# Per-quarter residual-add counting with quarter-wise squares for the norms, and unchained overflow-slot picks in the MoE routing tables

A Trainium2 kernel in raw Bass, reviewed for correctness before it was run.

## The reference

~~~python
import math
import jax, jax.numpy as jnp
from jax import lax
import numpy as np
D_MODEL = 1024
BATCH = 1
SEQ = 256
DEPTH = 2
DIFF_HEADS = 4
DIFF_QK_DIM = 64
DIFF_V_DIM = 2 * DIFF_QK_DIM
DIFF_WIDTH = DIFF_HEADS * DIFF_V_DIM
MLA_HEADS = 8
MLA_NOPE_DIM = 64
MLA_ROPE_DIM = 32
MLA_V_DIM = 64
MLA_Q_RANK = 384
MLA_KV_RANK = 256
MLA_WIDTH = MLA_HEADS * MLA_V_DIM
MIX_WIDTH = DIFF_WIDTH + MLA_WIDTH
ROPE_THETA = 10000.0
IN_DQ = DIFF_HEADS * 2 * DIFF_QK_DIM
IN_DK = DIFF_HEADS * 2 * DIFF_QK_DIM
IN_DV = DIFF_WIDTH
IN_MQ = MLA_Q_RANK
IN_MKV = MLA_KV_RANK + MLA_ROPE_DIM
IN_WIDTH = IN_DQ + IN_DK + IN_DV + IN_MQ + IN_MKV
N_BUCKETS = 32
MAX_EXACT = 16
MAX_DISTANCE = 128
D_FF = 2816
N_EXPERTS = 8
TOP_K = 2
Q_BLOCK = 128
NORM_EPS = 1e-6
ADA_CHUNKS = 6
kernel_name = 'hybrid_diffattn_mla_moe_adaln'
def rms_norm(x, g):
    xf = x.astype(jnp.float32)
    y = xf * lax.rsqrt(jnp.mean(xf * xf, axis=-1, keepdims=True) + NORM_EPS)
    return (y * g.astype(jnp.float32)).astype(x.dtype)
def rel_bucket(dist):
    n = jnp.maximum(dist, 0)
    nf = jnp.maximum(n, 1).astype(jnp.float32)
    large = MAX_EXACT + (jnp.log(nf / MAX_EXACT) / math.log(MAX_DISTANCE / MAX_EXACT)
                         * (N_BUCKETS - MAX_EXACT)).astype(jnp.int32)
    large = jnp.minimum(large, N_BUCKETS - 1)
    return jnp.where(n < MAX_EXACT, n, large)
def rope(x, positions):
    half = MLA_ROPE_DIM // 2
    inv_freq = ROPE_THETA ** (-jnp.arange(half, dtype=jnp.float32) / half)
    ang = positions.astype(jnp.float32)[..., None] * inv_freq
    ang = ang.reshape(ang.shape[:2] + (1,) * (x.ndim - 3) + (half,))
    cos = jnp.cos(ang).astype(x.dtype)
    sin = jnp.sin(ang).astype(x.dtype)
    x1, x2 = x[..., :half], x[..., half:]
    return jnp.concatenate([x1 * cos - x2 * sin, x2 * cos + x1 * sin], axis=-1)
def diff_attention(q, k, v, lam, positions, rel_bias):
    s = q.shape[1]
    scale = DIFF_QK_DIM ** -0.5
    outs = []
    for i in range(s // Q_BLOCK):
        q0, q1 = i * Q_BLOCK, (i + 1) * Q_BLOCK
        qb, kp, vp = q[:, q0:q1], k[:, :q1], v[:, :q1]
        dist = positions[:, q0:q1, None] - positions[:, None, :q1]
        bias = jnp.transpose(rel_bias[rel_bucket(dist)], (0, 3, 1, 2)).astype(jnp.float32)
        causal = jnp.arange(q0, q1)[:, None] >= jnp.arange(q1)[None, :]
        logits = jnp.einsum('bqhmd,bkhmd->bhmqk', qb, kp).astype(jnp.float32) * scale + bias[:, :, None]
        logits = jnp.where(causal, logits, -jnp.inf)
        p = jax.nn.softmax(logits, axis=-1)
        a = p[:, :, 0] - lam * p[:, :, 1]
        outs.append(jnp.einsum('bhqk,bkhd->bqhd', a.astype(v.dtype), vp))
    return jnp.concatenate(outs, axis=1)
def mla_attention(q_nope, q_rope, k_nope, k_rope, v):
    s = q_nope.shape[1]
    scale = (MLA_NOPE_DIM + MLA_ROPE_DIM) ** -0.5
    outs = []
    for i in range(s // Q_BLOCK):
        q0, q1 = i * Q_BLOCK, (i + 1) * Q_BLOCK
        causal = jnp.arange(q0, q1)[:, None] >= jnp.arange(q1)[None, :]
        logits = (jnp.einsum('bqhd,bkhd->bhqk', q_nope[:, q0:q1], k_nope[:, :q1])
                  + jnp.einsum('bqhr,bkr->bhqk', q_rope[:, q0:q1], k_rope[:, :q1])).astype(jnp.float32) * scale
        logits = jnp.where(causal, logits, -jnp.inf)
        p = jax.nn.softmax(logits, axis=-1)
        outs.append(jnp.einsum('bhqk,bkhd->bqhd', p.astype(v.dtype), v[:, :q1]))
    return jnp.concatenate(outs, axis=1)
def token_mixer(h, positions, layer, w_in, diff_lambda, diff_subln_g, rel_bias,
                mla_q_norm, w_uq, mla_kv_norm, w_ukv, w_o):
    b, s, _ = h.shape
    proj = h @ w_in
    cuts = [IN_DQ, IN_DQ + IN_DK, IN_DQ + IN_DK + IN_DV, IN_DQ + IN_DK + IN_DV + IN_MQ]
    dq, dk, dv, mq, mkv = jnp.split(proj, cuts, axis=-1)
    lam_init = 0.8 - 0.6 * math.exp(-0.3 * layer)
    lv = diff_lambda.astype(jnp.float32)
    lam = jnp.exp(jnp.sum(lv[0] * lv[1])) - jnp.exp(jnp.sum(lv[2] * lv[3])) + lam_init
    o_diff = diff_attention(dq.reshape(b, s, DIFF_HEADS, 2, DIFF_QK_DIM),
                            dk.reshape(b, s, DIFF_HEADS, 2, DIFF_QK_DIM),
                            dv.reshape(b, s, DIFF_HEADS, DIFF_V_DIM),
                            lam, positions, rel_bias)
    o_diff = (rms_norm(o_diff, diff_subln_g) * (1.0 - lam_init)).reshape(b, s, DIFF_WIDTH)
    q = (rms_norm(mq, mla_q_norm) @ w_uq).reshape(b, s, MLA_HEADS, MLA_NOPE_DIM + MLA_ROPE_DIM)
    q_nope = q[..., :MLA_NOPE_DIM]
    q_rope = rope(q[..., MLA_NOPE_DIM:], positions)
    kv = (rms_norm(mkv[..., :MLA_KV_RANK], mla_kv_norm) @ w_ukv).reshape(b, s, MLA_HEADS, MLA_NOPE_DIM + MLA_V_DIM)
    k_nope, v = kv[..., :MLA_NOPE_DIM], kv[..., MLA_NOPE_DIM:]
    k_rope = rope(mkv[..., MLA_KV_RANK:], positions)
    o_mla = mla_attention(q_nope, q_rope, k_nope, k_rope, v).reshape(b, s, MLA_WIDTH)
    return jnp.concatenate([o_diff, o_mla], axis=-1) @ w_o
def swiglu(h, w1, w3, w2):
    return (jax.nn.silu(h @ w1) * (h @ w3)) @ w2
def moe_ffn(h, w_router, w1, w3, w2):
    logits = (h @ w_router).astype(jnp.float32)
    top_v, top_i = lax.top_k(logits, TOP_K)
    top_w = jax.nn.softmax(top_v, axis=-1)
    gates = jnp.sum(jax.nn.one_hot(top_i, N_EXPERTS, dtype=jnp.float32) * top_w[..., None], axis=-2)
    y = jnp.zeros_like(h)
    for e in range(N_EXPERTS):
        y = y + gates[..., e:e + 1].astype(h.dtype) * swiglu(h, w1[e], w3[e], w2[e])
    return y
def setup_inputs(seed: int = 0) -> dict:
    key = jax.random.key(seed)
    ks = jax.random.split(key, 32)
    n_dense = (DEPTH + 1) // 2
    n_moe = DEPTH // 2
    f32 = jnp.float32
    def nrm(k, shape, scale):
        return jax.random.normal(k, shape, f32) * scale
    def gain(k, shape):
        return 1.0 + 0.01 * jax.random.normal(k, shape, f32)
    x = jax.random.normal(ks[0], (BATCH, SEQ, D_MODEL), f32)
    c = jax.random.normal(ks[1], (BATCH, D_MODEL), f32)
    offsets = jax.random.randint(ks[2], (BATCH, 1), 0, 4096, dtype=jnp.int32)
    positions = offsets + jnp.arange(SEQ, dtype=jnp.int32)[None, :]
    return {
        'x': x,
        'c': c,
        'positions': positions,
        'w_ada': nrm(ks[3], (DEPTH, D_MODEL, ADA_CHUNKS * D_MODEL), 0.1 * D_MODEL ** -0.5),
        'b_ada': nrm(ks[4], (DEPTH, ADA_CHUNKS * D_MODEL), 0.01),
        'g_attn': gain(ks[5], (DEPTH, D_MODEL)),
        'w_in': nrm(ks[6], (DEPTH, D_MODEL, IN_WIDTH), D_MODEL ** -0.5),
        'diff_lambda': nrm(ks[7], (DEPTH, 4, DIFF_QK_DIM), 0.1),
        'diff_subln_g': gain(ks[8], (DEPTH, DIFF_V_DIM)),
        'rel_bias': nrm(ks[9], (N_BUCKETS, DIFF_HEADS), 0.5),
        'mla_q_norm': gain(ks[10], (DEPTH, MLA_Q_RANK)),
        'w_uq': nrm(ks[11], (DEPTH, MLA_Q_RANK, MLA_HEADS * (MLA_NOPE_DIM + MLA_ROPE_DIM)), MLA_Q_RANK ** -0.5),
        'mla_kv_norm': gain(ks[12], (DEPTH, MLA_KV_RANK)),
        'w_ukv': nrm(ks[13], (DEPTH, MLA_KV_RANK, MLA_HEADS * (MLA_NOPE_DIM + MLA_V_DIM)), MLA_KV_RANK ** -0.5),
        'w_o': nrm(ks[14], (DEPTH, MIX_WIDTH, D_MODEL), MIX_WIDTH ** -0.5),
        'g_ffn': gain(ks[15], (DEPTH, D_MODEL)),
        'ffn_w1': nrm(ks[16], (n_dense, D_MODEL, D_FF), D_MODEL ** -0.5),
        'ffn_w3': nrm(ks[17], (n_dense, D_MODEL, D_FF), D_MODEL ** -0.5),
        'ffn_w2': nrm(ks[18], (n_dense, D_FF, D_MODEL), D_FF ** -0.5),
        'moe_router': nrm(ks[19], (n_moe, D_MODEL, N_EXPERTS), D_MODEL ** -0.5),
        'moe_w1': nrm(ks[20], (n_moe, N_EXPERTS, D_MODEL, D_FF), D_MODEL ** -0.5),
        'moe_w3': nrm(ks[21], (n_moe, N_EXPERTS, D_MODEL, D_FF), D_MODEL ** -0.5),
        'moe_w2': nrm(ks[22], (n_moe, N_EXPERTS, D_FF, D_MODEL), D_FF ** -0.5),
        'g_final': gain(ks[23], (D_MODEL,)),
    }
def reference(x, c, positions, w_ada, b_ada, g_attn, w_in, diff_lambda, diff_subln_g, rel_bias,
              mla_q_norm, w_uq, mla_kv_norm, w_ukv, w_o, g_ffn, ffn_w1, ffn_w3, ffn_w2,
              moe_router, moe_w1, moe_w3, moe_w2, g_final):
    cond = jax.nn.silu(c)
    for l in range(DEPTH):
        mod = cond @ w_ada[l] + b_ada[l]
        sh_a, sc_a, gt_a, sh_f, sc_f, gt_f = jnp.split(mod[:, None, :], ADA_CHUNKS, axis=-1)
        h = rms_norm(x, g_attn[l]) * (1.0 + sc_a) + sh_a
        x = x + (1.0 + gt_a) * token_mixer(h, positions, l, w_in[l], diff_lambda[l], diff_subln_g[l],
                                           rel_bias, mla_q_norm[l], w_uq[l], mla_kv_norm[l],
                                           w_ukv[l], w_o[l])
        h = rms_norm(x, g_ffn[l]) * (1.0 + sc_f) + sh_f
        if l % 2 == 0:
            y = swiglu(h, ffn_w1[l // 2], ffn_w3[l // 2], ffn_w2[l // 2])
        else:
            y = moe_ffn(h, moe_router[l // 2], moe_w1[l // 2], moe_w3[l // 2], moe_w2[l // 2])
        x = x + (1.0 + gt_f) * y
    return rms_norm(x, g_final)
_drawn_inputs = setup_inputs
def setup_inputs(seed=0):
    import zlib
    import numpy as np
    out = dict(_drawn_inputs(seed))
    spreads = {}
    factors = {'mla_q_norm': 8.0,
     'mla_kv_norm': 8.0,
     'g_ffn': 2.883,
     'g_final': 34.078,
     'diff_subln_g': 3.05}
    for name, (base, spread) in spreads.items():
        noise = np.random.default_rng([zlib.crc32(name.encode()), seed]).standard_normal(out[name].shape)
        drawn = base * np.exp(spread * noise) if base else spread * noise
        out[name] = __import__('jax').numpy.asarray(drawn.astype(out[name].dtype))
    for name, factor in factors.items():
        out[name] = (out[name] * factor).astype(out[name].dtype)
    return out
~~~

## The kernel before

This version passed the check below.

Parts that the change does not touch are left out, as marked.

~~~python
import math
from contextlib import ExitStack
import concourse.bass as bass
from concourse import mybir
F32 = mybir.dt.float32
F32R = mybir.dt.float32r
BF16 = mybir.dt.bfloat16
I32 = mybir.dt.int32
U32 = mybir.dt.uint32
ALU = mybir.AluOpType
ACT = mybir.ActivationFunctionType
AX = mybir.AxisListType
P = 128
D = 1024
SEQ = 256
TILES = SEQ // P
KC = D // P
DEPTH = 2
DIFF_HEADS = 4
MLA_HEADS = 8
QK = 64
ROPE = 32
HALF = ROPE // 2
MD = QK + ROPE
Q_RANK = 384
KV_RANK = 256
MKV = KV_RANK + ROPE
BUCKETS = 32
D_FF = 2816
FB = 256
BLOCKS = D_FF // FB
EXPERTS = 8
SLOTS = P
MAX_OVER = (2 * SEQ) // (SLOTS + 1)
MAX_PASS = EXPERTS + MAX_OVER
EPS = 1e-6
MASKED = -1e30
NB = 512
UNIT = 2048
RAW = 11
HIS = 3
THETA = 10000.0
BIAS_AT = (2, 3, 3, 2, 1)
BIAS_AT_UNIT = 1
BIAS_IN_STEP = 1
BIAS_SPLIT = 21
LAM_INIT = [0.8 - 0.6 * math.exp(-0.3 * l) for l in range(DEPTH)]
THRESHOLDS = list(range(1, 17)) + [math.ceil(16 * 8 ** ((b - 16) / 16) - 1e-9) for b in range(17, BUCKETS)]
IN_GROUPS = [("mq", 1536, Q_RANK), ("mkv", 1920, MKV), ("dq", 0, 512), ("dk", 512, 512), ("dv", 1024, 512)]
# ... lines 50 to 79 left out
CONSTS = {}
# ... lines 81 to 84 left out
N_CONST = _at
COLS = {}
# ... lines 87 to 91 left out
N_COLS = _at
def build(nc, x_in, pos_in, pos_cols, consts_in, cols_in, b_ada, rel_bias, diff_lambda, g_final, w_static, w_moe, out):
    UN = static_units()
    N_STATIC = len(UN)
# ... lines 96 to 102 left out
    N_SPLIT = len(split_units)
# ... lines 104 to 107 left out
    FFN = ffn_order()
    UPP = len(FFN)
    ffn_index = {name: r for r, name in enumerate(FFN)}
    assert UPP % RAW == 0 and UPP % HIS == 0
    with ExitStack() as ctx:
# ... lines 113 to 129 left out
        TH = sb("TH", [P, KC, SEQ], F32R)
        TL = sb("TL", [P, KC, SEQ], F32R)
# ... lines 132 to 221 left out
        sel_t = sb("sel_t", [P, TILES, MAX_PASS + 1])
        gate_t = sb("gate_t", [P, TILES, MAX_PASS + 2])
        count = sb("count", [P, EXPERTS])
        over = sb("over", [P, EXPERTS])
        rank = sb("rank", [P, EXPERTS + 1])
        over_hot = sb("over_hot", [P, MAX_OVER, EXPERTS])
        junk8 = sb("junk8", [P, 8])
        pass_f = sb("pass_f", [P, MAX_PASS + 2])
        pass_i = sb("pass_i", [P, MAX_PASS + 2], I32)
        assert max(top[0], end_attention) <= nc.sbuf_usable_end, (top[0], end_attention, nc.sbuf_usable_end)
        bank = [ctx.enter_context(nc.psum_tensor(f"bank{i}", [P, NB], F32)) for i in range(8)]
        bank = [b[:] for b in bank]
        ADA = bank[7]
# ... lines 235 to 244 left out
        def sem(name):
            return ctx.enter_context(nc.semaphore(name))
# ... lines 247 to 250 left out
        silu_c, ones_ready, cond_ready = sem("silu_c"), sem("ones_ready"), sem("cond_ready")
        lam_summed, lam_exped, angles, trig = sem("lam_summed"), sem("lam_exped"), sem("angles"), sem("trig")
        ada_part, ada_comb, ada_used = sem("ada_part"), sem("ada_comb"), sem("ada_used")
        mod_ready = sem("mod_ready")
        ssq_ready, pool_step, rstd_ready, xn_ready = sem("ssq_ready"), sem("pool_step"), sem("rstd_ready"), sem("xn_ready")
        filled, evacuated, split_t = sem("filled"), sem("evacuated"), sem("split_t")
        kn_done, acc_act, acc_dve = sem("kn_done"), sem("acc_act"), sem("acc_dve")
        roped = sem("roped")
        scored, soft, exped, recip = sem("scored"), sem("soft"), sem("exped"), sem("recip")
        pT_filled, pT_ready, pv_done, o_ready = sem("pT_filled"), sem("pT_ready"), sem("pv_done"), sem("o_ready")
        silu_done, act_done = sem("silu_done"), sem("act_done")
        aT_filled, aT_hi_ready, aT_lo_ready = sem("aT_filled"), sem("aT_hi_ready"), sem("aT_lo_ready")
        ffn_added = sem("ffn_added")
        dve_step = sem("dve_step")
        bias_started = sem("bias_started")
        router_split, xn_part_ready, routed, chosen, top_exp, placed_ps = (sem(n) for n in ("router_split", "xn_part_ready", "routed", "chosen", "top_exp", "placed_ps"))
        tables, slots_built, token_filled, token_ready = (sem(n) for n in ("tables", "slots_built", "token_filled", "token_ready"))
        gathered, xg_evac, xg_split = sem("gathered"), sem("xg_evac"), sem("xg_split")
        y_hi_ready, y_lo_ready, scattered, moe_added = (sem(n) for n in ("y_hi_ready", "y_lo_ready", "scattered", "moe_added"))
        silu_warm, logits_copied, moe_zero = sem("silu_warm"), sem("logits_copied"), sem("moe_zero")
        moe_in_x, final_ready, stored = sem("moe_in_x"), sem("final_ready"), sem("stored")
        acc_groups = []
        for l in range(DEPTH):
            acc_groups += [("in", l, gi) for gi in range(5)] + [("uq", l, 0), ("uq", l, 1), ("kn", l), ("v", l)]
            acc_groups += [("wo", l, 0), ("wo", l, 1)]
        acc_of = {g: q for q, g in enumerate(acc_groups)}
        act_count, dve_count, acc_free = 0, 0, []
        for g in acc_groups:
            if g[0] == "wo":
                dve_count += 1
                acc_free.append((acc_dve, dve_count))
            else:
                act_count += 1
                acc_free.append((acc_act, act_count))
        fills = []
        for l in range(DEPTH):
            fills += [("h", l, i) for i in range(4)] + [("mq", l, 0), ("mq", l, 1), ("ckv", l, 0)]
# ... lines 288 to 298 left out
        DIFF_STEPS = 1 + max(s for s, step in enumerate(steps) if step[0] == "diff")
        NS = len(steps)
        def n_keys(s):
            return P * (steps[s][2] + 1)
        def wait(eng, s, value):
            if not isinstance(value, int) or value > 0:
                eng.wait_ge(s, value)
        class Unit:
            def __init__(self, name, p=None):
# ... lines 308 to 332 left out
                self.parts = [(slice(a, b), slice(part * UNIT // 2, part * UNIT // 2 + b - a))
                              for part, (a, b) in enumerate(((0, cut), (cut, self.cols)))]
            def hi_cols(self, cs):
                shift = UNIT // 2 - self.cut if cs.start >= self.cut else 0
                return slice(cs.start + shift, cs.stop + shift)
        def act_hi(eng, u):
            eng.wait_ge(raw_loaded[u.slot], u.loaded)
            for part, (cs, hs) in enumerate(u.parts):
                wait(eng, unit_done, u.hi_free[part])
                nc.scalar.activation(w_hi[:, u.hi_slot, hs], raw[:, u.slot, cs], ACT.Copy).then_inc(hi_ready, 1)
        def dve_lo(eng, u):
            for part, (cs, hs) in enumerate(u.parts):
# ... lines 345 to 352 left out
        WO_STEPS = (11, 12, 13)
        H_WO = [split_of[("wo", l, 0, 0)] for l in range(DEPTH)]
        block = ctx.enter_context(nc.Block())
        @block.sync
        def _(sp):
            sp.dma_start(cols[:], cols_in).then_inc(cols_loaded, 16)
            sp.dma_start(consts[:], consts_in).then_inc(small_loaded, 16)
            sp.dma_start(pos_i[:], pos_cols).then_inc(small_loaded, 16)
            sp.dma_start(posk_i[:], pos_in.broadcast_to([P, SEQ])).then_inc(small_loaded, 16)
            sp.dma_start(rb[:].rearrange("p b h -> p (b h)"),
                         rel_bias.rearrange("(o b) h -> o (b h)", o=1).broadcast_to([P, BUCKETS * DIFF_HEADS])).then_inc(small_loaded, 16)
            sp.dma_start(lam_rows[:].rearrange("p l a d -> p (l a d)"),
                         diff_lambda.rearrange("(o l) a d -> o (l a d)", o=1).broadcast_to([P, DEPTH * 4 * QK])).then_inc(small_loaded, 16)
            sp.dma_start(x[:], x_in.rearrange("o (t p) n -> p (o t) n", p=P)).then_inc(x_loaded, 16)
            for n, (name, c, _) in enumerate(UN):
                if name == ("A", 3):
                    sp.wait_ge(acc_dve, 2)
                    sp.dma_start(gate_a[:], b_ada[1:2, 2 * D:3 * D].broadcast_to([P, D])).then_inc(gate_a_row, 16)
                if name == ("wo", 1, 0, 0):
                    sp.wait_ge(ffn_added, 1)
                    sp.dma_start(gate_f[:], b_ada[1:2, 5 * D:6 * D].broadcast_to([P, D])).then_inc(gate_f_row, 16)
                if n >= RAW:
                    sp.wait_ge(unit_done, done_of[n - RAW])
                sp.dma_start(raw[:, n % RAW, 0:c],
                             w_static[offset[n]:offset[n] + P * c].rearrange("(p c) -> p c", p=P)).then_inc(raw_loaded[n % RAW], 16)
            def expert_units(p, expert):
                for r in range(UPP):
                    n = N_STATIC + r
                    if r >= RAW:
                        sp.wait_ge(unit_done, Unit(r - RAW, p).done)
                    elif isinstance(p, int):
                        sp.wait_ge(unit_done, done_of[n - RAW])
                    else:
                        sp.wait_ge(unit_done, p * (2 * UPP) + (done_of[-1] + 2 * (r + 1 - RAW)))
                    sp.dma_start(raw[:, n % RAW, :], w_moe[bass.ds(expert, 1), r].rearrange("e p c -> p (e c)"))\
                        .then_inc(raw_loaded[n % RAW], 16)
            expert_units(0, 0)
            sp.wait_ge(tables, 1)
            n_pass = sp.value_load(pass_i[0:1, MAX_PASS + 1:MAX_PASS + 2], min_val=EXPERTS, max_val=MAX_PASS)
            with sp.Fori(1, n_pass) as p:
                expert = sp.value_load(pass_i[0:1, bass.ds(p, 1)], min_val=0, max_val=EXPERTS - 1)
                expert_units(p, expert)
            for r in range(2):
                n = N_STATIC + r
                sp.wait_ge(unit_done, n_pass * (2 * UPP) + (done_of[-1] + 2 * (r + 1 - RAW)))
                sp.dma_start(raw[:, n % RAW, :], w_moe[0, r]).then_inc(raw_loaded[n % RAW], 16)
            sp.wait_ge(acc_dve, 4)
            sp.dma_start(gate_a[:], g_final.unsqueeze(0).broadcast_to([P, D])).then_inc(gate_a_row, 16)
            for t in range(TILES):
                sp.wait_ge(final_ready, t + 1)
                sp.dma_start(out[0, t * P:(t + 1) * P, :], xn[:, t, :]).then_inc(stored, 16)
            sp.wait_ge(stored, 16 * TILES)
        @block.gpsimd
        def _(pool):
            nc.gpsimd.memset(neg_half[:], -0.5).then_inc(pool_step, 1)
            pool.wait_ge(pool_step, 1)
            done = 1
            for (kind, l), r in rms.items():
                if kind == "final":
                    pool.wait_ge(xn_part_ready, 2)
                    nc.gpsimd.memset(moe_out[:], 0.0).then_inc(moe_zero, 1)
                parts = {"lat": [(0, 2, Q_RANK), (2, 4, KV_RANK)], "sub": [(0, 8, 2 * QK)]}.get(kind, [(0, 2, D)])
                pool.wait_ge(ssq_ready, r + 1)
                for a, b, width in parts:
                    nc.gpsimd.tensor_scalar(ms[:, r, a:b], ssq[:, r, a:b], 1.0 / width, EPS, ALU.mult, ALU.add).then_inc(pool_step, 1)
                    done += 1
                pool.wait_ge(pool_step, done)
                b = parts[-1][1]
                nc.gpsimd.tensor_tensor(rstd[:, r, 0:b], ms[:, r, 0:b], neg_half[:, 0:b], ALU.pow).then_inc(rstd_ready, 1)
        @block.scalar
        def _(act):
            act.wait_ge(cols_loaded, 16)
            nc.scalar.activation(cond[:], col("c"), ACT.Silu).then_inc(silu_c, 1)
            act.wait_ge(small_loaded, 80)
            act.dma_start(gate_a[:], b_ada[0:1, 2 * D:3 * D].broadcast_to([P, D])).then_inc(gate_a_row, 16)
            act.dma_start(gate_f[:], b_ada[0:1, 5 * D:6 * D].broadcast_to([P, D])).then_inc(gate_f_row, 16)
            act.wait_ge(lam_summed, 4)
            nc.scalar.activation(lam_exp[:], lam_sum[:], ACT.Exp).then_inc(lam_exped, 1)
            act.wait_ge(angles, 1)
            nc.scalar.activation(sin[:], ang[:], ACT.Sin).then_inc(trig, 1)
            nc.scalar.activation(cos[:], ang_c[:], ACT.Sin).then_inc(trig, 1)
            def squares(event, parts, last=True):
                for i, (src, dst, c) in enumerate(parts):
                    ins = nc.scalar.activation(dst, src, ACT.Square, accum_out=ssq[:, rms[event], c:c + 1])
                if last:
                    ins.then_inc(ssq_ready, 1)
            def x_squares(event):
                squares(event, [(x[:, t, :], xn[:, t, :], t) for t in range(TILES)])
            def ada_partials(G):
                act.wait_ge(unit_done, Unit(("ada", *ada_groups[G], 1)).done)
                wait(act, ada_comb, G - 1)
                nc.scalar.activation(ada_p[:, G % 2, :], ADA, ACT.Copy).then_inc(ada_part, 1)
            def evac_split(fill, scale, shift):
                f, s = fill_of[fill], sfill_of[fill]
                act.wait_ge(filled, f + 1)
                wait(act, split_t, 2 * (s - 1))
                for i in range(len(scale)):
                    ins = nc.scalar.activation(h32[:, s % 2, i * SEQ:(i + 1) * SEQ], bank[4 + f % 3][:, i * SEQ:(i + 1) * SEQ],
# ... lines 451 to 463 left out
            def evac_acc(group, dst0, dst1, width, view=None):
                q = acc_of[group]
                if group[0] == "kn":
                    act.wait_ge(kn_done, group[1] + 1)
                else:
                    act.wait_ge(unit_done, acc_last(group).done)
                for t, dst in ((0, dst0), (1, dst1)):
                    src = bank[2 * (q % 2) + t][:, 0:width]
                    ins = nc.scalar.activation(dst, view(src) if view else src, ACT.Copy)
                ins.then_inc(acc_act, 1)
            def head_squares(hp):
                return [(o[:, t, h * P:(h + 1) * P], h32[:, 1 - hp, (2 * t + h % 2) * P:(2 * t + h % 2 + 1) * P], 4 * t + h)
                        for t in range(TILES) for h in (2 * hp, 2 * hp + 1)]
            def attention(l):
                def copy_pT(s):
                    S = NS * l + s
                    act.wait_ge(pT_filled, S + 1)
                    wait(act, pv_done, S - 1)
                    w = 2 * n_keys(s)
                    nc.scalar.activation(pT[s % 2][:, 0:w], bank[3 + s % 2][:, 0:w], ACT.Copy).then_inc(pT_ready, 1)
                first = 4 if l == 0 else 22
                n_ada = 8 if l == 0 else 2
                for s in range(NS + 2):
                    S = NS * l + s
# ... lines 488 to 491 left out
                    if s < NS:
                        act.wait_ge(soft, 2 * (S + 1))
                        n = n_keys(s)
                        for hh in range(2):
                            nc.scalar.activation(probs[:, s % 3, hh, 0:n], probs[:, s % 3, hh, 0:n], ACT.Exp,
                                                 bias=neg_max[:, s, hh:hh + 1], accum_out=psum_p[:, s, hh:hh + 1]).then_inc(exped, 1)
                    if s == 9:
                        act.wait_ge(o_ready, NS * l + 4)
# ... lines 500 to 502 left out
            def layer_attention(l):
                h0 = split_of[("in", l, 0, 0)]
                if l == 0:
                    act.wait_ge(x_loaded, 16)
                    x_squares(("h", 0))
                    for G in range(4):
                        ada_partials(G)
                else:
                    act_hi(act, split_unit(h0 + 2))
                    act.wait_ge(ffn_added, 1)
                    x_squares(("h", 1))
                evac_h("h", l)
                if l == 0:
                    for h in range(3):
                        act_hi(act, split_unit(h))
                for gi, (name, _, w) in enumerate(IN_GROUPS):
                    act_hi(act, split_unit(h0 + 2 * gi + 3))
# ... lines 520 to 522 left out
                    if name == "mkv":
                        act.wait_ge(acc_act, acc_free[acc_of[("in", l, 1)]][1])
                        squares(("lat", l), [(mq[:, t, :], h32[:, t, 0:Q_RANK], t) for t in range(TILES)] +
                                [(mkv[:, t, 0:KV_RANK], ada_p[:, t, 0:KV_RANK], 2 + t) for t in range(TILES)])
# ... lines 527 to 545 left out
                act_hi(act, split_unit(H_WO[l] + 3))
                for i in range(3 if l == 0 else 0):
                    act_hi(act, split_unit(H_WO[l] + 4 + i))
                if l == 1:
                    for i in range(2):
                        act_hi(act, Unit(i, 0))
                act.wait_ge(acc_dve, 2 * (l + 1))
                x_squares(("f", l))
                if l == 1:
                    act.wait_ge(xn_ready, 8)
                    nc.scalar.activation(xn_part[0][:], xn[:], ACT.Copy).then_inc(xn_part_ready, 1)
                evac_h("f", l)
            def silu_part(j, tiles, up, base_s):
                act.wait_ge(unit_done, up.done)
                wait(act, act_done, base_s + tiles * j)
                for t in range(tiles):
                    b = bank[4 + t] if tiles == 2 else bank[2 + j % 2]
# ... lines 563 to 589 left out
            def evac_gathered(base):
                for b in range(2):
                    act.wait_ge(gathered, base * 2 + (b + 1))
                    if b == 0:
                        wait(act, xg_split, base * 2)
                    for c in range(4 * b, 4 * b + 4):
                        ins = nc.scalar.activation(xg32[:, c, :], bank[5 + b][:, (c % 4) * P:(c % 4 + 1) * P], ACT.Identity,
# ... lines 597 to 606 left out
            with act.Fori(0, n_pass) as p:
# ... lines 608 to 627 left out
                act_hi(act, Unit(UPP + 1, p))
                act.wait_ge(unit_done, Unit(ffn_index[("C", BLOCKS - 1)], p).done)
                for b in range(2):
                    nc.scalar.activation(y_hi[:, b * NB:(b + 1) * NB], bank[b], ACT.Copy).then_inc(y_hi_ready, 1)
            for t in range(TILES):
                act.wait_ge(moe_in_x, t + 1)
                ins = nc.scalar.activation(xn[:, t, :], x[:, t, :], ACT.Square, accum_out=ssq[:, rms[("final", 1)], t:t + 1])
            ins.then_inc(ssq_ready, 1)
        @block.vector
        def _(dve):
            steps_done = [0]
            def link(ins):
                steps_done[0] += 1
                ins.then_inc(dve_step, 1)
                dve.wait_ge(dve_step, steps_done[0])
            def mark(ins):
# ... lines 644 to 753 left out
            def attention(l):
                def take_o(s):
                    S = NS * l + s
# ... lines 757 to 778 left out
                for s in range(NS + 3):
                    S = NS * l + s
                    if s < NS:
# ... lines 782 to 785 left out
                        if (l, kind, hp, t, m) == (0, "diff", 1, 0, 0):
                            bias_more(BUCKETS)
                            dve.wait_ge(dve_step, max(last_bias))
                        if kind == "diff":
                            add, scale = bias[:, 2 * hp:2 * hp + 2, at:at + n], QK ** -0.5
# ... lines 791 to 795 left out
                        w = probs[:, s % 3, :, 0:n]
                        nc.vector.scalar_tensor_tensor(w, b, scale, add, ALU.mult, ALU.add).then_inc(soft, 1)
                        dve.wait_ge(soft, 2 * S + 1)
                        nc.vector.tensor_reduce(neg_max[:, s, :], w, AX.X, ALU.max, negate=True).then_inc(soft, 1)
# ... lines 800 to 813 left out
            def layer_attention(l):
# ... lines 815 to 846 left out
                link(rope(k1, k2, k1, k2, [P, TILES, HALF], True))
                dve.wait_ge(acc_act, acc_free[acc_of[("v", l)]][1])
                for t in range(TILES):
                    mark(nc.vector.tensor_copy(kfull[:, t, :, QK:MD], mkv[:, t, KV_RANK:MKV].unsqueeze(1).to_broadcast([P, MLA_HEADS, ROPE])))
# ... lines 851 to 863 left out
                for nh in range(2):
                    q = acc_of[("wo", l, nh)]
                    if nh == 1:
                        for i in range(2):
                            dve_lo(dve, split_unit(H_WO[l] + 4 + i) if l == 0 else Unit(i, 0))
                    dve.wait_ge(unit_done, acc_last(("wo", l, nh)).done)
                    cs = slice(nh * NB, (nh + 1) * NB)
                    wait(dve, acc_dve, 2 * l + nh)
                    gated_add(gate_a, [(2 * (q % 2) + t, t, cs) for t in range(TILES)]).then_inc(acc_dve, 1)
                if l == 0:
                    dve_lo(dve, split_unit(H_WO[l] + 6))
                if l == 1:
                    link(nc.vector.tensor_copy(router_hi[:], col("router")))
                    nc.vector.tensor_tensor(router_lo[:], col("router"), router_hi[:].bitcast(F32), ALU.subtract).then_inc(router_split, 1)
                    nc.vector.tensor_copy(ident_b[:], ident).then_inc(router_split, 1)
                normalise_x(("f", l))
                for i in range(4):
                    split_fill(("f", l, i), 2 * i, 2)
            def gated_add(gate, parts):
                scaled, added = [], []
                wait(dve, dve_step, steps_done[0])
                for i in range(len(parts) + 1):
                    if i < len(parts):
                        b, t, cs = parts[i]
                        if i >= 2:
                            dve.wait_ge(dve_step, added[i - 2])
                        scaled.append(mark(nc.vector.tensor_tensor(tmp[:, i % 2, :], bank[b], gate[:, cs], ALU.mult)))
                    if i:
                        b, t, cs = parts[i - 1]
                        dve.wait_ge(dve_step, scaled[i - 1])
                        ins = nc.vector.tensor_tensor(x[:, t, cs], x[:, t, cs], tmp[:, (i - 1) % 2, :], ALU.add)
                        if i < len(parts):
                            added.append(mark(ins))
                return ins
            def act_part(j, tiles, base_s):
                for t in range(tiles):
                    dve.wait_ge(silu_done, base_s + (tiles * j + t + 1))
                    if t == 0:
                        wait(dve, aT_filled, (base_s if isinstance(base_s, int) else base_s - BLOCKS) + j)
                    b = bank[4 + t] if tiles == 2 else bank[2 + j % 2]
                    nc.vector.tensor_tensor(act_f[:, t, :], b[:, FB:2 * FB], silu[:, t, :], ALU.mult).then_inc(act_done, 1)
# ... lines 905 to 917 left out
                if j:
                    dve_lo(dve, split_unit(h0 + ffn_index[("C", j - 1)] + 3))
                if j < 10:
                    ada_take(12 + j)
            aT_lo_part(BLOCKS - 1, 2, 0)
            dve.wait_ge(unit_done, Unit(("C", BLOCKS - 1)).done)
            gated_add(gate_f, [(b, b // 2, slice((b % 2) * NB, (b % 2 + 1) * NB)) for b in range(4)]).then_inc(ffn_added, 1)
            layer_attention(1)
            dve.wait_ge(xn_part_ready, 1)
            nc.vector.tensor_tensor(xn_rest[:], xn[:], xn_part[0][:], ALU.subtract).then_inc(xn_part_ready, 1)
            dve.wait_ge(routed, 2)
            link(nc.vector.tensor_copy(rl[:].rearrange("p t e -> p (t e)"), bank[7][:, 0:TILES * EXPERTS]))
            for t in range(TILES):
# ... lines 931 to 938 left out
            link(nc.vector.tensor_tensor(sel_t[:, :, 0:EXPERTS], hot[:, :, 0, :], hot[:, :, 1, :], ALU.add))
            nc.vector.memset(pos_t[:], 0.0).then_inc(chosen, 1)
            dve.wait_ge(xn_part_ready, 3)
            nc.vector.tensor_tensor(xn_part[2][:], xn_rest[:], xn_part[1][:], ALU.subtract).then_inc(xn_part_ready, 1)
# ... lines 943 to 962 left out
            for e in range(EXPERTS):
                link(nc.vector.tensor_tensor(rank[:, e + 1:e + 2], rank[:, e:e + 1], over[:, e:e + 1], ALU.add))
            link(nc.vector.memset(pass_f[:], 0.0))
            mark(nc.vector.tensor_copy(pass_f[:, 0:EXPERTS], iota[:, 0:EXPERTS]))
            mark(nc.vector.tensor_scalar(pass_f[:, MAX_PASS + 1:MAX_PASS + 2], rank[:, EXPERTS:EXPERTS + 1], float(EXPERTS), None, ALU.add))
            for i in range(MAX_OVER):
                c = EXPERTS + i
                link(nc.vector.scalar_tensor_tensor(over_hot[:, i, :], rank[:, 0:EXPERTS], float(i), over[:], ALU.is_equal, ALU.mult))
                def pick(dst, src):
                    link(nc.vector.tensor_tensor_reduce(out=junk8[:], in0=over_hot[:, i, :], in1=src, scale=1.0, scalar=0.0,
                                                        op0=ALU.mult, op1=ALU.add, accum_out=dst))
                pick(pass_f[:, c:c + 1], iota[:, 0:EXPERTS])
                for t in range(TILES):
                    pick(sel_t[:, t, c:c + 1], sel_t[:, t, 0:EXPERTS])
                    pick(gate_t[:, t, 1 + c:2 + c], gate_t[:, t, 1:1 + EXPERTS])
                    pick(pos_t[:, t, c:c + 1], pos_t[:, t, 0:EXPERTS])
            link(nc.vector.tensor_scalar(pos_t[:, :, EXPERTS:MAX_PASS], pos_t[:, :, EXPERTS:MAX_PASS], float(SLOTS), None, ALU.subtract))
            nc.vector.tensor_copy(pass_i[:], pass_f[:]).then_inc(tables, 1)
            def split_gathered(base):
                dve.wait_ge(xg_evac, base * 2 + 2)
                nc.vector.tensor_copy(xg_hi[:], xg32[:]).then_inc(xg_split, 1)
                dve.wait_ge(xg_split, base * 2 + 1)
                nc.vector.tensor_tensor(xg_lo[:], xg32[:], xg_hi[:].bitcast(F32), ALU.subtract).then_inc(xg_split, 1)
            def add_results(p, first, end):
                for i in range(first, end):
                    t, cs = i // 2, slice((i % 2) * NB, (i % 2 + 1) * NB)
                    dve.wait_ge(scattered, p * 4 + (i + 1))
                    nc.vector.scalar_tensor_tensor(moe_out[:, t, cs], bank[5 + i % 3], gate_t[:, t, bass.ds(p, 1)], moe_out[:, t, cs],
                                                   ALU.mult, ALU.add).then_inc(moe_added, 1)
            split_gathered(0)
            dve.wait_ge(tables, 1)
            n_pass = dve.value_load(pass_i[0:1, MAX_PASS + 1:MAX_PASS + 2], min_val=EXPERTS, max_val=MAX_PASS)
            with dve.Fori(0, n_pass) as p:
# ... lines 996 to 1017 left out
                for b in range(2):
                    dve.wait_ge(y_hi_ready, p * 2 + (b + 3))
                    cs = slice(b * NB, (b + 1) * NB)
                    nc.vector.tensor_tensor(y_lo[:, cs], bank[b], y_hi[:, cs].bitcast(F32), ALU.subtract).then_inc(y_lo_ready, 1)
            add_results(n_pass, 0, 4)
            dve.wait_ge(moe_added, n_pass * 4 + 4)
            for t in range(TILES):
                link(nc.vector.tensor_tensor(moe_out[:, t, :], moe_out[:, t, :], gate_f[:], ALU.mult))
                nc.vector.tensor_tensor(x[:, t, :], x[:, t, :], moe_out[:, t, :], ALU.add).then_inc(moe_in_x, 1)
            r = rms[("final", 1)]
            dve.wait_ge(rstd_ready, r + 1)
            dve.wait_ge(gate_a_row, 48)
            for t in range(TILES):
                nc.vector.scalar_tensor_tensor(xn[:, t, :], x[:, t, :], rstd[:, r, t:t + 1], gate_a[:], ALU.mult, ALU.mult).then_inc(final_ready, 1)
        @block.tensor
        def _(pe):
            def products(dst, first, last, hi, lo, u, cs):
                wh, wl = w_hi[:, u.hi_slot, u.hi_cols(cs)], w_lo[:, u.slot, cs]
                nc.tensor.matmul(dst, hi, wh, start=first, stop=False)
# ... lines 1037 to 1041 left out
            def ada_unit(G, kh):
# ... lines 1043 to 1045 left out
                if kh == 0:
                    wait(pe, ada_used, G)
                for k in range(4):
                    ins = nc.tensor.matmul(ADA[32 * k:32 * k + 32, :], cond_rep[:, 4 * kh + k, :], raw[:, u.slot, k * NB:(k + 1) * NB],
# ... lines 1050 to 1060 left out
            def fill(name, blocks, need=None):
                f = fill_of[name]
                wait(pe, evacuated, f - 2)
                for i, (src, rows) in enumerate(blocks):
                    ins = nc.tensor.transpose(bank[4 + f % 3][0:rows, i * P:(i + 1) * P], src, ident)
# ... lines 1066 to 1091 left out
            def attention(l):
                def score(s):
                    S = NS * l + s
# ... lines 1095 to 1108 left out
                def transpose_probs(s):
                    S = NS * l + s
# ... lines 1111 to 1119 left out
                def values(s):
                    S = NS * l + s
# ... lines 1122 to 1139 left out
                for s in range(NS + 3):
# ... lines 1141 to 1148 left out
                    if s < 2 * n_ada:
                        G = first + s // 2
                        ada_unit(G, s % 2)
            def layer_attention(l):
                pe.wait_ge(xn_ready, rms[("h", l)] + 1)
                fill_tokens("h", l, lambda t, c: xn[:, t, c * P:(c + 1) * P], KC)
                for gi, (_, _, w) in enumerate(IN_GROUPS):
                    run_group(("in", l, gi), [Unit(("in", l, gi, kh)) for kh in range(2)], [range(4), range(4, 8)], w,
                              None if gi else "h")
                pe.wait_ge(xn_ready, rms[("lat", l)] + 1)
                fill_tokens("mq", l, lambda t, c: mq[:, t, c * P:(c + 1) * P], 3)
                fill_tokens("ckv", l, lambda t, c: mkv[:, t, c * P:(c + 1) * P], 2)
                pe.wait_ge(acc_act, acc_free[acc_of[("in", l, 4)]][1])
                for qk, src in ((0, dq), (1, dk)):
                    for hp in range(2):
# ... lines 1164 to 1168 left out
                for n, name in enumerate(("kn", "v")):
                    q = acc_of[(name, l)]
                    pe.wait_ge(*acc_free[q - 2])
                    for k in range(2):
                        pe.wait_ge(lo_ready, u.ready[k])
# ... lines 1174 to 1179 left out
                    if n == 0:
                        ins.then_inc(kn_done, 1)
                pe.wait_ge(roped, l + 1)
                for qk in range(2):
                    for hp in range(4):
                        def src(t, h):
                            return qfull[:, t, h * MD:(h + 1) * MD] if qk == 0 else kfull[:, t, h, :]
                        fill(("mT", l, qk, hp), [(src(t, 2 * hp + hh), MD) for hh in range(2) for t in range(TILES)])
                attention(l)
                pe.wait_ge(o_ready, NS * (l + 1))
                pe.wait_ge(xn_ready, rms[("sub", l)] + 1)
                fill_tokens("o", l, lambda t, c: o[:, t, c * P:(c + 1) * P], KC)
                for nh in range(2):
                    run_group(("wo", l, nh), [Unit(("wo", l, nh, kh)) for kh in range(2)], [range(4), range(4, 8)], NB,
                              None if nh else "o")
                pe.wait_ge(xn_ready, rms[("f", l)] + 1)
                fill_tokens("f", l, lambda t, c: xn[:, t, c * P:(c + 1) * P], KC)
            def up_half(j, kh, tiles, u, stationary, base_s):
                if kh == 0:
                    wait(pe, act_done, base_s + (2 * j if tiles == 2 else j - 1))
                for k in range(4):
                    if k in (0, 2):
# ... lines 1202 to 1210 left out
            def transpose_act(j, tiles, base_s, base_h):
                pe.wait_ge(act_done, base_s + tiles * (j + 1))
                wait(pe, aT_lo_ready, base_h + j)
                b = bank[6 if tiles == 2 else 4]
                for c in range(2):
# ... lines 1216 to 1232 left out
            pe.wait_ge(cond_ready, 1)
            for G in range(4):
                for kh in range(2):
                    ada_unit(G, kh)
                ada_combine(G)
            layer_attention(0)
            pe.wait_ge(acc_dve, 2)
            pe.wait_ge(evacuated, fill_of[("f", 0, 3)] + 1)
            for j in range(BLOCKS):
                up_half(j, 0, 2, Unit(("A", j)), chunk, 0)
                if j:
                    transpose_act(j - 1, 2, 0, 0)
                up_half(j, 1, 2, Unit(("B", j)), chunk, 0)
                if j:
                    down(j - 1, 2, Unit(("C", j - 1)), 0,
                         then=(lambda: transpose_act(BLOCKS - 1, 2, 0, 0)) if j == BLOCKS - 1 else None)
                if j < 10:
                    for kh in range(2):
                        ada_unit(12 + j, kh)
                    ada_combine(12 + j)
            down(BLOCKS - 1, 2, Unit(("C", BLOCKS - 1)), 0)
            pe.wait_ge(ffn_added, 1)
            layer_attention(1)
            pe.wait_ge(router_split, 2)
            for c in range(KC):
                wait_chunk("f", 1, c)
                rh, rlo = router_hi[:, c * EXPERTS:(c + 1) * EXPERTS], router_lo[:, c * EXPERTS:(c + 1) * EXPERTS]
                dst = bank[7][0:EXPERTS, 0:SEQ]
# ... lines 1261 to 1284 left out
            def scatter(p, first, end):
                pe.wait_ge(y_lo_ready, p * 2 + 2)
                pe.wait_ge(token_ready, p + 1)
                for i in range(first, end):
# ... lines 1289 to 1292 left out
                    nc.tensor.matmul(dst, token_of[:, t * P:(t + 1) * P], y_hi[:, cs], start=True, stop=False)
                    nc.tensor.matmul(dst, token_of[:, t * P:(t + 1) * P], y_lo[:, cs], start=False, stop=True).then_inc(scattered, 1)
            def slots_chunk(c, t):
                return xg_hi[:, c, :], xg_lo[:, c, :]
# ... lines 1297 to 1383 left out
def kernel(**inputs):
# ... lines 1385 to 1390 left out
    for name, a in _pack({k: _np.asarray(v) for k, v in inputs.items()}, _np).items():
        arrays[f"in_{name}"] = a
        args.append(nc.dram_tensor(f"in_{name}", a.shape, _mybir.dt.from_np(a.dtype), kind="ExternalInput").ap())
    out = nc.dram_tensor("out", (1, SEQ, D), F32, kind="ExternalOutput").ap()
# ... lines 1395 to 1397 left out
~~~

## The change

The change shortens two serial stretches. One semaphore, `x_added`, now counts every 512-column residual add on the Vector engine, so the Scalar engine can square each quarter of `x` as soon as it is final; GpSimd adds the two half-row sums before the mean. In the routing tables, each pick gets its own scratch row in `picked`, so the picks issue back to back with one wait before and one after, replacing a wait after every instruction.

~~~diff
--- before.py
+++ after.py
@@ -224,9 +224,9 @@
         count = sb("count", [P, EXPERTS])
         over = sb("over", [P, EXPERTS])
         rank = sb("rank", [P, EXPERTS + 1])
         over_hot = sb("over_hot", [P, MAX_OVER, EXPERTS])
-        junk8 = sb("junk8", [P, 8])
+        picked = sb("picked", [P, MAX_OVER, 1 + 3 * TILES, EXPERTS])
         pass_f = sb("pass_f", [P, MAX_PASS + 2])
         pass_i = sb("pass_i", [P, MAX_PASS + 2], I32)
         assert max(top[0], end_attention) <= nc.sbuf_usable_end, (top[0], end_attention, nc.sbuf_usable_end)
         bank = [ctx.enter_context(nc.psum_tensor(f"bank{i}", [P, NB], F32)) for i in range(8)]
@@ -253,15 +253,14 @@
         ada_part, ada_comb, ada_used = sem("ada_part"), sem("ada_comb"), sem("ada_used")
         mod_ready = sem("mod_ready")
         ssq_ready, pool_step, rstd_ready, xn_ready = sem("ssq_ready"), sem("pool_step"), sem("rstd_ready"), sem("xn_ready")
         filled, evacuated, split_t = sem("filled"), sem("evacuated"), sem("split_t")
-        kn_done, acc_act, acc_dve = sem("kn_done"), sem("acc_act"), sem("acc_dve")
+        kn_done, acc_act, x_added = sem("kn_done"), sem("acc_act"), sem("x_added")
         roped = sem("roped")
         scored, soft, exped, recip = sem("scored"), sem("soft"), sem("exped"), sem("recip")
         pT_filled, pT_ready, pv_done, o_ready = sem("pT_filled"), sem("pT_ready"), sem("pv_done"), sem("o_ready")
         silu_done, act_done = sem("silu_done"), sem("act_done")
         aT_filled, aT_hi_ready, aT_lo_ready = sem("aT_filled"), sem("aT_hi_ready"), sem("aT_lo_ready")
-        ffn_added = sem("ffn_added")
         dve_step = sem("dve_step")
         bias_started = sem("bias_started")
         router_split, xn_part_ready, routed, chosen, top_exp, placed_ps = (sem(n) for n in ("router_split", "xn_part_ready", "routed", "chosen", "top_exp", "placed_ps"))
         tables, slots_built, token_filled, token_ready = (sem(n) for n in ("tables", "slots_built", "token_filled", "token_ready"))
@@ -273,13 +272,13 @@
         for l in range(DEPTH):
             acc_groups += [("in", l, gi) for gi in range(5)] + [("uq", l, 0), ("uq", l, 1), ("kn", l), ("v", l)]
             acc_groups += [("wo", l, 0), ("wo", l, 1)]
         acc_of = {g: q for q, g in enumerate(acc_groups)}
-        act_count, dve_count, acc_free = 0, 0, []
+        WO_ADDED, FFN_ADDED = [(2, 4), (10, 12)], 8
+        act_count, acc_free = 0, []
         for g in acc_groups:
             if g[0] == "wo":
-                dve_count += 1
-                acc_free.append((acc_dve, dve_count))
+                acc_free.append((x_added, WO_ADDED[g[1]][g[2]]))
             else:
                 act_count += 1
                 acc_free.append((acc_act, act_count))
         fills = []
@@ -365,12 +364,12 @@
                          diff_lambda.rearrange("(o l) a d -> o (l a d)", o=1).broadcast_to([P, DEPTH * 4 * QK])).then_inc(small_loaded, 16)
             sp.dma_start(x[:], x_in.rearrange("o (t p) n -> p (o t) n", p=P)).then_inc(x_loaded, 16)
             for n, (name, c, _) in enumerate(UN):
                 if name == ("A", 3):
-                    sp.wait_ge(acc_dve, 2)
+                    sp.wait_ge(x_added, WO_ADDED[0][1])
                     sp.dma_start(gate_a[:], b_ada[1:2, 2 * D:3 * D].broadcast_to([P, D])).then_inc(gate_a_row, 16)
                 if name == ("wo", 1, 0, 0):
-                    sp.wait_ge(ffn_added, 1)
+                    sp.wait_ge(x_added, FFN_ADDED)
                     sp.dma_start(gate_f[:], b_ada[1:2, 5 * D:6 * D].broadcast_to([P, D])).then_inc(gate_f_row, 16)
                 if n >= RAW:
                     sp.wait_ge(unit_done, done_of[n - RAW])
                 sp.dma_start(raw[:, n % RAW, 0:c],
@@ -395,9 +394,9 @@
             for r in range(2):
                 n = N_STATIC + r
                 sp.wait_ge(unit_done, n_pass * (2 * UPP) + (done_of[-1] + 2 * (r + 1 - RAW)))
                 sp.dma_start(raw[:, n % RAW, :], w_moe[0, r]).then_inc(raw_loaded[n % RAW], 16)
-            sp.wait_ge(acc_dve, 4)
+            sp.wait_ge(x_added, WO_ADDED[1][1])
             sp.dma_start(gate_a[:], g_final.unsqueeze(0).broadcast_to([P, D])).then_inc(gate_a_row, 16)
             for t in range(TILES):
                 sp.wait_ge(final_ready, t + 1)
                 sp.dma_start(out[0, t * P:(t + 1) * P, :], xn[:, t, :]).then_inc(stored, 16)
@@ -412,8 +411,12 @@
                     pool.wait_ge(xn_part_ready, 2)
                     nc.gpsimd.memset(moe_out[:], 0.0).then_inc(moe_zero, 1)
                 parts = {"lat": [(0, 2, Q_RANK), (2, 4, KV_RANK)], "sub": [(0, 8, 2 * QK)]}.get(kind, [(0, 2, D)])
                 pool.wait_ge(ssq_ready, r + 1)
+                if (kind, l) == ("h", 1) or kind == "f":
+                    nc.gpsimd.tensor_tensor(ssq[:, r, 0:2], ssq[:, r, 0:2], ssq[:, r, 2:4], ALU.add).then_inc(pool_step, 1)
+                    done += 1
+                    pool.wait_ge(pool_step, done)
                 for a, b, width in parts:
                     nc.gpsimd.tensor_scalar(ms[:, r, a:b], ssq[:, r, a:b], 1.0 / width, EPS, ALU.mult, ALU.add).then_inc(pool_step, 1)
                     done += 1
                 pool.wait_ge(pool_step, done)
@@ -437,8 +440,14 @@
                 if last:
                     ins.then_inc(ssq_ready, 1)
             def x_squares(event):
                 squares(event, [(x[:, t, :], xn[:, t, :], t) for t in range(TILES)])
+            def quarter_squares(event, quarters):
+                for added, t, half in quarters:
+                    act.wait_ge(x_added, added)
+                    cs = slice(half * NB, (half + 1) * NB)
+                    ins = nc.scalar.activation(xn[:, t, cs], x[:, t, cs], ACT.Square, accum_out=ssq[:, rms[event], 2 * half + t:2 * half + t + 1])
+                ins.then_inc(ssq_ready, 1)
             def ada_partials(G):
                 act.wait_ge(unit_done, Unit(("ada", *ada_groups[G], 1)).done)
                 wait(act, ada_comb, G - 1)
                 nc.scalar.activation(ada_p[:, G % 2, :], ADA, ACT.Copy).then_inc(ada_part, 1)
@@ -508,10 +517,9 @@
                     for G in range(4):
                         ada_partials(G)
                 else:
                     act_hi(act, split_unit(h0 + 2))
-                    act.wait_ge(ffn_added, 1)
-                    x_squares(("h", 1))
+                    quarter_squares(("h", 1), [(FFN_ADDED - 3 + 2 * t + half, t, half) for t in range(TILES) for half in range(2)])
                 evac_h("h", l)
                 if l == 0:
                     for h in range(3):
                         act_hi(act, split_unit(h))
@@ -548,10 +556,9 @@
                     act_hi(act, split_unit(H_WO[l] + 4 + i))
                 if l == 1:
                     for i in range(2):
                         act_hi(act, Unit(i, 0))
-                act.wait_ge(acc_dve, 2 * (l + 1))
-                x_squares(("f", l))
+                quarter_squares(("f", l), [(WO_ADDED[l][half] - 1 + t, t, half) for half in range(2) for t in range(TILES)])
                 if l == 1:
                     act.wait_ge(xn_ready, 8)
                     nc.scalar.activation(xn_part[0][:], xn[:], ACT.Copy).then_inc(xn_part_ready, 1)
                 evac_h("f", l)
@@ -867,10 +874,9 @@
                         for i in range(2):
                             dve_lo(dve, split_unit(H_WO[l] + 4 + i) if l == 0 else Unit(i, 0))
                     dve.wait_ge(unit_done, acc_last(("wo", l, nh)).done)
                     cs = slice(nh * NB, (nh + 1) * NB)
-                    wait(dve, acc_dve, 2 * l + nh)
-                    gated_add(gate_a, [(2 * (q % 2) + t, t, cs) for t in range(TILES)]).then_inc(acc_dve, 1)
+                    gated_add(gate_a, [(2 * (q % 2) + t, t, cs) for t in range(TILES)], WO_ADDED[l][nh])
                 if l == 0:
                     dve_lo(dve, split_unit(H_WO[l] + 6))
                 if l == 1:
                     link(nc.vector.tensor_copy(router_hi[:], col("router")))
@@ -878,24 +884,22 @@
                     nc.vector.tensor_copy(ident_b[:], ident).then_inc(router_split, 1)
                 normalise_x(("f", l))
                 for i in range(4):
                     split_fill(("f", l, i), 2 * i, 2)
-            def gated_add(gate, parts):
-                scaled, added = [], []
-                wait(dve, dve_step, steps_done[0])
+            def gated_add(gate, parts, count):
+                scaled = []
+                before = count - len(parts)
+                wait(dve, x_added, before)
                 for i in range(len(parts) + 1):
                     if i < len(parts):
                         b, t, cs = parts[i]
                         if i >= 2:
-                            dve.wait_ge(dve_step, added[i - 2])
+                            dve.wait_ge(x_added, before + i - 1)
                         scaled.append(mark(nc.vector.tensor_tensor(tmp[:, i % 2, :], bank[b], gate[:, cs], ALU.mult)))
                     if i:
                         b, t, cs = parts[i - 1]
                         dve.wait_ge(dve_step, scaled[i - 1])
-                        ins = nc.vector.tensor_tensor(x[:, t, cs], x[:, t, cs], tmp[:, (i - 1) % 2, :], ALU.add)
-                        if i < len(parts):
-                            added.append(mark(ins))
-                return ins
+                        nc.vector.tensor_tensor(x[:, t, cs], x[:, t, cs], tmp[:, (i - 1) % 2, :], ALU.add).then_inc(x_added, 1)
             def act_part(j, tiles, base_s):
                 for t in range(tiles):
                     dve.wait_ge(silu_done, base_s + (tiles * j + t + 1))
                     if t == 0:
@@ -920,9 +924,9 @@
                 if j < 10:
                     ada_take(12 + j)
             aT_lo_part(BLOCKS - 1, 2, 0)
             dve.wait_ge(unit_done, Unit(("C", BLOCKS - 1)).done)
-            gated_add(gate_f, [(b, b // 2, slice((b % 2) * NB, (b % 2 + 1) * NB)) for b in range(4)]).then_inc(ffn_added, 1)
+            gated_add(gate_f, [(b, b // 2, slice((b % 2) * NB, (b % 2 + 1) * NB)) for b in range(4)], FFN_ADDED)
             layer_attention(1)
             dve.wait_ge(xn_part_ready, 1)
             nc.vector.tensor_tensor(xn_rest[:], xn[:], xn_part[0][:], ALU.subtract).then_inc(xn_part_ready, 1)
             dve.wait_ge(routed, 2)
@@ -965,18 +969,20 @@
             link(nc.vector.memset(pass_f[:], 0.0))
             mark(nc.vector.tensor_copy(pass_f[:, 0:EXPERTS], iota[:, 0:EXPERTS]))
             mark(nc.vector.tensor_scalar(pass_f[:, MAX_PASS + 1:MAX_PASS + 2], rank[:, EXPERTS:EXPERTS + 1], float(EXPERTS), None, ALU.add))
             for i in range(MAX_OVER):
+                mark(nc.vector.scalar_tensor_tensor(over_hot[:, i, :], rank[:, 0:EXPERTS], float(i), over[:], ALU.is_equal, ALU.mult))
+            dve.wait_ge(dve_step, steps_done[0])
+            for i in range(MAX_OVER):
                 c = EXPERTS + i
-                link(nc.vector.scalar_tensor_tensor(over_hot[:, i, :], rank[:, 0:EXPERTS], float(i), over[:], ALU.is_equal, ALU.mult))
-                def pick(dst, src):
-                    link(nc.vector.tensor_tensor_reduce(out=junk8[:], in0=over_hot[:, i, :], in1=src, scale=1.0, scalar=0.0,
+                picks = [(pass_f[:, c:c + 1], iota[:, 0:EXPERTS])]
+                for t in range(TILES):
+                    picks += [(sel_t[:, t, c:c + 1], sel_t[:, t, 0:EXPERTS]), (gate_t[:, t, 1 + c:2 + c], gate_t[:, t, 1:1 + EXPERTS]),
+                              (pos_t[:, t, c:c + 1], pos_t[:, t, 0:EXPERTS])]
+                for k, (dst, src) in enumerate(picks):
+                    mark(nc.vector.tensor_tensor_reduce(out=picked[:, i, k, :], in0=over_hot[:, i, :], in1=src, scale=1.0, scalar=0.0,
                                                         op0=ALU.mult, op1=ALU.add, accum_out=dst))
-                pick(pass_f[:, c:c + 1], iota[:, 0:EXPERTS])
-                for t in range(TILES):
-                    pick(sel_t[:, t, c:c + 1], sel_t[:, t, 0:EXPERTS])
-                    pick(gate_t[:, t, 1 + c:2 + c], gate_t[:, t, 1:1 + EXPERTS])
-                    pick(pos_t[:, t, c:c + 1], pos_t[:, t, 0:EXPERTS])
+            dve.wait_ge(dve_step, steps_done[0])
             link(nc.vector.tensor_scalar(pos_t[:, :, EXPERTS:MAX_PASS], pos_t[:, :, EXPERTS:MAX_PASS], float(SLOTS), None, ALU.subtract))
             nc.vector.tensor_copy(pass_i[:], pass_f[:]).then_inc(tables, 1)
             def split_gathered(base):
                 dve.wait_ge(xg_evac, base * 2 + 2)
@@ -1235,9 +1241,9 @@
                 for kh in range(2):
                     ada_unit(G, kh)
                 ada_combine(G)
             layer_attention(0)
-            pe.wait_ge(acc_dve, 2)
+            pe.wait_ge(x_added, WO_ADDED[0][1])
             pe.wait_ge(evacuated, fill_of[("f", 0, 3)] + 1)
             for j in range(BLOCKS):
                 up_half(j, 0, 2, Unit(("A", j)), chunk, 0)
                 if j:
@@ -1250,9 +1256,9 @@
                     for kh in range(2):
                         ada_unit(12 + j, kh)
                     ada_combine(12 + j)
             down(BLOCKS - 1, 2, Unit(("C", BLOCKS - 1)), 0)
-            pe.wait_ge(ffn_added, 1)
+            pe.wait_ge(x_added, FFN_ADDED)
             layer_attention(1)
             pe.wait_ge(router_split, 2)
             for c in range(KC):
                 wait_chunk("f", 1, c)
~~~

## The check

The check is the build for the chip, then a run in the instruction-level simulator with its race detector on. The run must end, and the outputs must be finite and agree with the reference within bounds. The ways it can end:

A. it passes
B. a data race: two accesses to the same memory (SBUF, PSUM or DRAM) that nothing orders, a PSUM bank conflict among them
C. a semaphore race: a wait that different increments can meet, or an increment or clear that is not ordered with a wait and can change what the wait sees
D. deadlock or hang: instructions wait on each other for ever, whether the build finds the cycle, the simulator stops, or the run times out
E. NaN or inf turns up in an output or on the way
F. wrong values: finite, but they differ from the reference by more than the check allows
G. a read of memory that was never written or still holds another tile's data, or an access out of bounds
H. the build refuses the kernel: no space, an operand or instruction that the hardware rules do not allow, or a check of the builder such as low-precision accumulation
I. the chip stops the program with an error

## The review, before the run

**Counts on `x_added`.** Only the Vector engine increments it, once per add in `gated_add`.
- The calls add 2 and 2 (layer 0 `wo`), 4 (FFN), then 2 and 2 (layer 1 `wo`). The totals are 2, 4, 8, 10, 12.
- These match `WO_ADDED, FFN_ADDED = [(2, 4), (10, 12)], 8`, and `before = count - len(parts)` gives 0, 2, 4, 8, 10.
- Old `acc_dve` 2 becomes 4, old `ffn_added` 1 becomes 8, and old `acc_dve` 4 becomes 12. The shown SP, PE and `acc_free` waits all agree.
- One in-order engine increments it, so a wait has only one meaning.

**Quarter order.** FFN parts run b = 0..3 with t = b//2 and half = b%2, giving counts 5..8. `FFN_ADDED - 3 + 2 * t + half` gives the same. For `wo`, half is `nh` and t is inner: `WO_ADDED[l][half] - 1 + t` gives 1, 2, 3, 4 and 9, 10, 11, 12. Each square reads a quarter already final, while the adds still running write other columns of `x`.

**`tmp` inside `gated_add`.** Product i reuses slot i%2 after `dve.wait_ge(x_added, before + i - 1)`, which is add i-2 finished. Each add waits on `scaled[i - 1]`. This is correct for both 2 and 4 parts.

**The dropped opening wait on `dve_step`.** This deserves the least trust. It used to cover earlier Vector writes of `gate` and the earlier uses of `tmp` counted on `dve_step`.
- What remains is `before`, plus the preceding `unit_done` wait on the last `wo` or `C` unit.
- PE cannot finish that unit without the Vector engine's low parts and splits (`lo_ready`, `split_t`, `aT_lo_ready`). Vector work older than those is therefore ordered transitively.
- Between those increments and `gated_add`, the shown code issues only `dve_lo`, which touches neither `tmp` nor a gate, and, for the second `wo` call, the first `gated_add`, which `before` covers.
- The gate groups of layer 0 are taken during attention, and `gate_a` of layer 1 during FFN blocks 4 and 5. Both are well before their use. Part of this code is not shown.

**Gate reloads.** SP overwrites `gate_a` at 4 and 12 and `gate_f` at 8. The last add of each set follows its products, so the reads are finished.

**`xn` as scratch, now written earlier.** For ("h", 1), the previous contents were read by PE transposes. ACT already waited for `filled` in `evac_h`, so the new writes come after. `normalise_x` writes `xn` only after `rstd_ready`, which follows all four squares.

**`ssq`.** Columns `2 * half + t` cover 0..3, and the "sub" norm already uses eight columns. GpSimd adds 2:4 into 0:2 for ("h",1) and both "f" events, exactly the events that use `quarter_squares`. It waits on `pool_step` before the mean. ("h",0) and "final" still write two columns and skip the add. One increment on the last ACT instruction matches the existing `squares`.

**Picks.** MAX_OVER is 512 // 129 = 3, so c is 8, 9, 10.
- Reads of `sel_t` and `pos_t` are columns 0:8 and writes are 8..10. `gate_t` reads 1:9 and writes 9..11. `pass_f` writes 8..10, away from 0:8 and 12.
- `picked[:, i, k, :]` has k up to 6 in a dimension of 7, so no two picks share scratch.
- All `over_hot` rows are waited for before the first pick, and every pick before the `pos_t` subtraction and the `pass_i` copy.

**PSUM.** `acc_free[q - 2]` for layer 1's first two groups now waits on 2 and 4, and PE also waits on 8 before that layer. No bank gains a concurrent user.

**Deadlock.** The `act_hi` calls that the second `wo` half depends on still precede the squares in ACT order.

**Space.** `picked` costs 672 bytes per partition against 32, and the build assert checks it. The margin is not visible. A leftover use of a removed name in unseen lines would also stop the build, but all shown uses are converted.

**Numerics.** A row's sum of squares is split in two fp32 halves, which changes only rounding.

A 0.87, B 0.04, C 0.01, D 0.01, E 0.005, F 0.015, G 0.01, H 0.035, I 0.005.

Forecast: A

## The result

The version passed the check.

## Why

The version passed, so the new counts, the new scratch and the removed waits all held under the simulator's race detector and the value comparison.

**One counter in place of two.** The five calls of `gated_add` add 2, 2, 4, 2 and 2, so `x_added` stands at 2, 4, 8, 10 and 12 after them. That is what `WO_ADDED, FFN_ADDED = [(2, 4), (10, 12)], 8` says, and `before = count - len(parts)` gives 0, 2, 4, 8 and 10. Only the Vector engine increments it, in order, so a value names exactly one add.

**The quarter order.** The two kinds of call run in different orders. The feed-forward call has `b // 2` as the tile, so its adds 5 to 8 are tile outer and half inner, and `FFN_ADDED - 3 + 2 * t + half` follows that. The `wo` calls run half outer, and `WO_ADDED[l][half] - 1 + t` follows that. Had the `wo` order been used for the feed-forward adds, the square of tile 1, half 0 would have waited for 6, while its add is the seventh: a read of `x` racing with its writer (not run).

**`tmp` with two slots.** From i = 2 on, product i waits for `before + i - 1`, which is add i-2, the last reader of its slot; against the adds of earlier calls, the first two rely on the wait for `before`. Each add waits for `scaled[i - 1]`. Waiting for one less would let a product overwrite a slot that an add may still be reading (not run).

**The halved sums.** The columns `2 * half + t` fill 0 to 3 of `ssq`. GpSimd folds 2:4 into 0:2 under `(kind, l) == ("h", 1) or kind == "f"`, which names the three events that use `quarter_squares`, and it waits on `pool_step` before the mean. Without the fold, the mean would cover half a row and the scale would be about 1.4 times too large (not run). Folding an event that still writes two columns would read columns that were not written for it (not run).

**The picks.** `MAX_OVER` is 512 // 129 = 3, and each overflow slot has 1 + 3 * 2 = 7 picks, so 21 picks use 21 rows of `picked`. Sources are the first eight entries (`gate_t` 1 to 8); destinations start at 8 (`gate_t` at 9). No pick reads another's result. One wait covers all rows of `over_hot` before them, and one covers all picks before `pos_t` is shifted and `pass_f` is copied. Keeping the shared `junk8` without the waits would have left 21 unordered writes to it (not run).

**What is not settled.** `gated_add` no longer opens with a wait for every earlier `dve_step`. Earlier Vector writes of the gates must then be ordered through later waits, such as the `unit_done` wait before the call. The pass shows that the race detector found nothing there, but only the DMA loads of the gates are printed; Vector code that writes them, and any other use of `tmp`, would be in the left-out lines, so the exact chain cannot be quoted. The SBUF margin left beside the 672 bytes of `picked` is not shown either; the build's assert accepted it.

## On a chip

The VectorE page of the Trainium skill says that on trn2 a Vector instruction can read stale data that the instruction just before it wrote, when no semaphore stands between them; by the code, each such read in the changed lines keeps a wait, as far as the writers are printed: the gate chain and the code that fills `over`, `gate_t` and `pos_t` lie at least partly in left-out lines. The page's hang rule concerns two SBUF inputs that start in different quadrants, and the changed Vector instructions shown take operands over all partitions, so none of them is such an instruction. Nothing shown measures how much time the change saves.

## The review in hindsight

The forecast was right. What decided it was matching two different orders against two different formulas: it listed b = 0..3 as tile outer for the feed-forward adds and half outer for `wo`, and got 5 to 8, then 1 to 4 and 9 to 12. It also traced `tmp` to add i-2 and checked the source and destination columns of every pick.

It named the dropped opening wait as the place of least trust, which is fair. One step there rests on less than it says: it places layer 1's `gate_a` in "FFN blocks 4 and 5". That takes the adaLN groups to run in chunk order, while the printed code looks them up through `ada_groups[G]`, whose contents are left out. The review does add that part of the code is not shown.

## What to carry to other kernels

When one counting semaphore replaces several, write out its value after every call and check each wait against the order in which that call really runs; two callers may walk the same tiles in different orders. When a chain of waits becomes one wait before and one after, give every instruction its own scratch and check that no destination is another's source or destination. When a blanket wait is dropped, list what it covered and find the later wait that still covers each item, since the VectorE page of the Trainium skill says program order alone does not make a same-engine read after write safe.
